# A change to a kernel

A Trainium2 kernel in raw Bass. Each change is traced through the code before it is run; then its result is given, and at the end why.

## The inputs

From the reference program:

~~~python
D_MODEL = 1024
BATCH = 1
SEQ = 512
DEPTH = 2
DEC_BATCH = 8
DEC_SEQ = 8
PAST_LEN = 2048
PAGE_SIZE = 128
N_A = DEPTH // 2
N_B = DEPTH - N_A
CONV_WIDTH = 31
D_FF = 4 * D_MODEL
PLE_DIM = 256
N_HEADS = 8
QK_NOPE = 128
QK_ROPE = 64
V_HEAD = 128
KV_LORA = 512
Q_LORA = 768
ROPE_THETA = 10000.0
Q_BLOCK = 128
EPS = 1e-6
SM_SCALE = (QK_NOPE + QK_ROPE) ** -0.5
kernel_name = 'yoco_conformer_mla_decoder_step'
_drawn_inputs = setup_inputs
def setup_inputs(seed: int = 0) -> dict:
    key = jax.random.key(seed)
    ks = iter(jax.random.split(key, 48))
    def nrm(shape, scale):
        return jax.random.normal(next(ks), shape, jnp.float32) * scale
    def gain(shape):
        return 1.0 + nrm(shape, 0.05)
    n_pages = PAST_LEN // PAGE_SIZE
    n_used = DEC_BATCH * n_pages
    n_phys = n_used + n_used // 4
    page_table = jax.random.permutation(next(ks), n_phys)[:n_used].reshape(DEC_BATCH, n_pages).astype(jnp.int32)
    return {
        'x_prompt': nrm((BATCH, SEQ, D_MODEL), 1.0),
        'x_sample': nrm((DEC_BATCH, DEC_SEQ, D_MODEL), 1.0),
        'state_conv': nrm((N_A, DEC_BATCH, CONV_WIDTH - 1, D_MODEL), 1.0),
        'cache_kv_latent': nrm((n_phys, PAGE_SIZE, KV_LORA), 1.0),
        'cache_k_rope': nrm((n_phys, PAGE_SIZE, QK_ROPE), 1.0),
        'page_table': page_table,
        'p_prompt': nrm((DEPTH, BATCH, SEQ, PLE_DIM), 1.0),
        'p_sample': nrm((DEPTH, DEC_BATCH, DEC_SEQ, PLE_DIM), 1.0),
        'norm_mix_pre': gain((DEPTH, D_MODEL)),
        'norm_mix_post': gain((DEPTH, D_MODEL)),
        'norm_ff_pre': gain((DEPTH, D_MODEL)),
        'norm_ff_post': gain((DEPTH, D_MODEL)),
        'conv_pw1': nrm((N_A, D_MODEL, 2 * D_MODEL), D_MODEL ** -0.5),
        'conv_dw': nrm((N_A, CONV_WIDTH, D_MODEL), CONV_WIDTH ** -0.5),
        'conv_dw_bias': nrm((N_A, D_MODEL), 0.01),
        'conv_ln_g': gain((N_A, D_MODEL)),
        'conv_ln_b': nrm((N_A, D_MODEL), 0.01),
        'conv_pw2': nrm((N_A, D_MODEL, D_MODEL), D_MODEL ** -0.5),
        'kv_in_norm': gain((D_MODEL,)),
        'w_dkv': nrm((D_MODEL, KV_LORA + QK_ROPE), D_MODEL ** -0.5),
        'kv_norm': gain((KV_LORA,)),
        'w_uk': nrm((KV_LORA, N_HEADS, QK_NOPE), KV_LORA ** -0.5),
        'w_uv': nrm((KV_LORA, N_HEADS, V_HEAD), KV_LORA ** -0.5),
        'w_dq': nrm((N_B, D_MODEL, Q_LORA), D_MODEL ** -0.5),
        'q_norm': gain((N_B, Q_LORA)),
        'w_uq': nrm((N_B, Q_LORA, N_HEADS * (QK_NOPE + QK_ROPE)), Q_LORA ** -0.5),
        'w_o': nrm((N_B, N_HEADS * V_HEAD, D_MODEL), (N_HEADS * V_HEAD) ** -0.5),
        'w_up': nrm((DEPTH, D_MODEL, D_FF), D_MODEL ** -0.5),
        'w_down': nrm((DEPTH, D_FF, D_MODEL), D_FF ** -0.5),
        'ple_proj': nrm((DEPTH, PLE_DIM, D_MODEL), PLE_DIM ** -0.5),
        'ple_gate': nrm((DEPTH, D_MODEL, D_MODEL), D_MODEL ** -0.5),
    }
def setup_inputs(seed=0):
    import zlib
    import numpy as np
    out = dict(_drawn_inputs(seed))
    spreads = {}
    factors = {'conv_dw_bias': 2.947, 'conv_ln_b': 6.042}
    for name, (base, spread) in spreads.items():
        noise = np.random.default_rng([zlib.crc32(name.encode()), seed]).standard_normal(out[name].shape)
        drawn = base * np.exp(spread * noise) if base else spread * noise
        out[name] = __import__('jax').numpy.asarray(drawn.astype(out[name].dtype))
    for name, factor in factors.items():
        out[name] = (out[name] * factor).astype(out[name].dtype)
    return out
~~~

## The kernel

This version passes the check below. Parts that the changes do not touch are left out, as marked.

~~~python
from contextlib import ExitStack
import numpy as np
import concourse.bass as bass
from concourse import mybir
F32 = mybir.dt.float32
F32R = mybir.dt.float32r
I32 = mybir.dt.int32
ACT = mybir.ActivationFunctionType
ALU = mybir.AluOpType
AX = mybir.AxisListType
P = 128
D = 1024
KT = D // P
TP, TS = 512, 64
T = TP + TS
H = T // 2
NS, TQ = 8, 8
CW = 31
FF = 4 * D
FC = 4
NCH = FF // P // FC
PLE = 256
NH, DN, DR, DV = 8, 128, 64, 128
CL, QL = 512, 768
PAGES, PAGE = 16, 128
EPS = 1e-6
SCALE = (DN + DR) ** -0.5
NEG = -1e30
RING, WRING = 4, 2
SLOT = 4 * (CL + DR)
WSLOT = 2048
VP = TP + CW - 1
VSQ = TQ + CW - 1
VW = VP + NS * VSQ
class Order:
    def __init__(self, keys):
        self.at = {k: n + 1 for n, k in enumerate(keys)}
    def __call__(self, *key):
        return self.at[key]
# ... lines 40 to 44 left out
PARTS, KIND = [], []
# ... lines 46 to 53 left out
LANDED = [16 * sum(PARTS[g % RING:g + 1:RING]) for g in range(len(PARTS))]
# ... lines 55 to 88 left out
BANKS = 4
# ... lines 90 to 98 left out
def decoder_step(nc, io):
    with ExitStack() as ctx:
        def sb(name, shape, dt=F32):
            return ctx.enter_context(nc.sbuf_tensor(name, shape, dt))
        def sem(name):
            return ctx.enter_context(nc.semaphore(name))
        bank = [ctx.enter_context(nc.psum_tensor(f"bank{i}", [P, 512], F32)) for i in range(8)]
        X = sb("X", [P, KT, T])
        AH, AL = sb("AH", [P, KT, T], F32R), sb("AL", [P, KT, T], F32R)
        BH, BL = sb("BH", [P, FC, T], F32R), sb("BL", [P, FC, T], F32R)
        Y = sb("Y", [P, KT, T])
        RAW = sb("RAW", [P, RING, SLOT])
        WH, WL = sb("WH", [P, WRING, WSLOT], F32R), sb("WL", [P, WRING, WSLOT], F32R)
        R1, R2 = sb("R1", [P, 2, H]), sb("R2", [P, 2, H])
        acc, sq = sb("acc", [P, 2, H]), sb("sq", [P, 2, H])
        scaled, prod = sb("scaled", [P, 2, H]), sb("prod", [P, 2, H])
        root = sb("root", [P, 2, H])
        ident, ones = sb("ident", [P, P]), sb("ones", [P, P])
# ... lines 117 to 120 left out
        S = sb("S", [P, 8064])
        V = S[:, 0:KT * VW].rearrange("p (m c) -> p m c", m=KT)
        v0 = KT * VW
        state_out = S[:, v0:v0 + 1024].rearrange("p (b c) -> p b c", b=2)
        x_stage = S[:, v0:v0 + D]
        taps_stage = RAW[:, 2, 0:D]
        state_stage = RAW[:, 3, 0:2 * D].rearrange("p (g n) -> p g n", g=2)
        yflat = Y[:, :, :].rearrange("p m t -> p (m t)")
        p_stage = S[:, 0:5 * PLE].rearrange("p (b c) -> p b c", b=5)
        QR = S[:, 0:2304].rearrange("p (j t) -> p j t", j=4)
# ... lines 131 to 141 stand in the diff
        vn = root[:, :, :].rearrange("p a b -> p (a b)")[:, 0:TP]
        ukT = acc[:, :, :].rearrange("p a b -> p (a b)")[:, 0:TP]
        PB = [prod[:, :, :].rearrange("p a b -> p (a b)")[:, 0:TP],
              scaled[:, :, :].rearrange("p a b -> p (a b)")[:, 0:TP]]
# ... lines 146 to 152 stand in the diff
        consts, ones_set, vecs, x_in, x_stage_in = sem("consts"), sem("ones_set"), sem("vecs"), sem("x_in"), sem("x_stage_in")
        turned, unturned = sem("turned"), sem("unturned")
        sq_done, acc_done, sum_done, root_done, rstd_done = (sem("sq_done"), sem("acc_done"), sem("sum_done"),
                                                             sem("root_done"), sem("rstd_done"))
        row_step = sem("row_step")
        a_hi, a_lo, x_done, sc_done = sem("a_hi"), sem("a_lo"), sem("x_done"), sem("sc_done")
        xg_done, y_out = sem("xg_done"), [sem("y_out0"), sem("y_out1")]
        out_sem = sem("out_sem")
# ... lines 161 to 166 left out
        conv_step, v_done, gate_sig = sem("conv_step"), sem("v_done"), sem("gate_sig")
# ... lines 168 to 172 left out
        relu_done, sq_relu, u_hi, u_lo = sem("relu_done"), sem("sq_relu"), sem("u_hi"), sem("u_lo")
# ... lines 174 to 180 left out
        def unit_end(phase, h):
            last = {"pw1": 2, "pw2": 2, "dkv": 1, "dq": 2, "uq": 2, "wo": 2, "gate0": 2, "gate1": 2,
# ... lines 183 to 186 left out
        read_before = {"sw": "pw1", "ff0": "pw2", "kv": "gate0", "mx": "dkv", "cq": "dq", "ff1": "wo"}
        gain_of = {"x0": "mix_pre0", "ff0": "ff_pre0", "g0": None, "kv": "kv_in", "mx": "mix_pre1",
                   "cq": "q_norm", "ff1": "ff_pre1", "g1": None, "sw": None}
        tokens = [(b * P, P) for b in range(4)] + [(TP, TS)]
        SLABS = {n: s for n, s, *_ in PHASES}
# ... lines 192 to 198 stand in the diff
                return x_done, XU(*key)
            if st == "sw":
                return sw_val, KT * h + m + 1
            return (ck_val, 4 * h + m + 1) if st == "ck" else (a_lo, A(*key))
        kvt_done, kvt_used = sem("kvt_done"), sem("kvt_used")
        v_mm, v_used, uk_mm, uk_used, ql_mm, ql_used = (sem("v_mm"), sem("v_used"), sem("uk_mm"), sem("uk_used"),
                                                        sem("ql_mm"), sem("ql_used"))
# ... lines 206 to 217 stand in the diff
        block = ctx.enter_context(nc.Block())
        def cache_loads(sp):
            g0 = RAW0["cache"]
            with sp.Fori(0, NS) as i:
                sp.dma_start(table[:], io["page_table"][bass.ds(i, 1), :]).then_inc(table_in, 16)
                sp.wait_ge(table_in, 16)
                sp.sem_clear(table_in)
                for j in range(RING):
                    pages = [sp.value_load(table[0:1, 4 * j + q:4 * j + q + 1], min_val=0,
                                           max_val=io["cache_kv_latent"].shape[0] - 1) for q in range(4)]
                    sp.wait_ge(pe_read_raw, 1 + j + RING * i)
                    sp.wait_ge(ones_set, 1)
# ... lines 230 to 240 stand in the diff
        def _(sp):
            def put(g, parts, dst_slot, i=None, per=0):
                for dst, src in parts:
                    sp.dma_start(dst, src).then_inc(landed[g % RING], 16)
            def slot(g, a, b):
                return RAW[:, g % RING, a:b]
            def cols(w, kt, c0, n):
                return w.rearrange("(k p) n -> p k n", p=P)[:, :, c0:c0 + n] if kt else None
            def free(g, i=0):
                kind, j = KIND[g - RING]
                if kind == "cache":
                    sp.wait_ge(pe_read_raw, 4 + j + 1)
# ... lines 253 to 263 left out
            def mlp(layer, phase):
                up = io["w_up"][layer].rearrange("(k p) (c n) -> p c k n", p=P, n=256)
                down = io["w_down"][layer].rearrange("(c k p) n -> p c k n", p=P, k=FC)
                g0, d0 = RAW0[phase], DENSE0[phase]
# ... lines 268 to 344 left out
            for j in range(6):
# ... lines 346 to 349 left out
                for n, h in enumerate(heads):
                    sp.dma_start(dst[:, :, n * (e1 - e0):(n + 1) * (e1 - e0)], uq[:, :, h, e0:e1])\
                        .then_inc(landed[g % RING], 16)
            for j in range(4):
                g = RAW0["kvh"] + j
                free(g)
                for n, w in enumerate((io["w_uk"], io["w_uv"])):
                    sp.dma_start(slot(g, 1024 * n, 1024 * n + 1024).rearrange("p (k n) -> p k n", k=4),
                                 w.rearrange("(k p) h n -> p k (h n)", p=P)[:, :, 256 * j:256 * j + 256])\
# ... lines 359 to 365 stand in the diff
                free(g)
                sp.dma_start(slot(g, 0, WSLOT).rearrange("p (k n) -> p k n", k=4),
                             io["w_uv"].rearrange("(k p) h n -> p k (h n)", p=P)[:, :, 512 * j:512 * j + 512])\
                    .then_inc(landed[g % RING], 16)
            dense("wo", io["w_o"][0], KT, 256)
            sp.wait_ge(a_lo, A("o", 1, NH - 1))
            load_p(1)
# ... lines 373 to 378 stand in the diff
            g, k, j = dense_slabs[d]
            return 1024 if (k, j) == ("dkv", 2) else floats.get(k, 2048)
        def landed_at(d):
            g = dense_slabs[d][0]
            return landed[g % RING], LANDED[g]
# ... lines 384 to 389 left out
        def _(act):
# ... lines 391 to 468 left out
            for h in range(2):
# ... lines 470 to 473 left out
                for m in range(KT):
# ... lines 475 to 478 left out
                    nc.scalar.activation(prod[:, n % 2, :], scaled[:, SC("sw", h, m) % 2, :], ACT.Sigmoid,
                                         bias=gain("ln_b", m), scale=gain("ln_g", m)).then_inc(sw_sig, 1)
# ... lines 481 to 495 left out
            def mlp(layer):
# ... lines 497 to 517 left out
                for e in range(4):
                    kt, part = e // 2, e % 2
# ... lines 520 to 592 left out
            for hd in range(NH):
# ... lines 594 to 599 left out
                def exp(qb):
# ... lines 601 to 605 left out
                    nc.scalar.activation(PB[n % 2][:, 0:w], bank[4 + n % 2][:, 0:w], ACT.Exp, scale=SCALE,
                                         bias=tiny[:, c + 1:c + 2], accum_out=tiny[:, c + 2:c + 3]).then_inc(s_exp, 1)
# ... lines 608 to 624 left out
                pt(2)
                pt(3)
                act.wait_ge(pv_mm, hd + 1)
# ... lines 628 to 643 stand in the diff
            for hd in range(NH):
                if hd % 4 == 0:
                    hi(DENSE0["uv"] + hd // 4 + 1)
                act.wait_ge(uv_mm, hd + 1)
                nc.scalar.activation(AH[:, hd, TP:T], bank[hd % 4][:, 0:TS], ACT.Copy).then_inc(a_hi, 1)
# ... lines 649 to 667 left out
        def _(pool):
# ... lines 669 to 673 left out
            def add(st, h, m, src, own=True):
# ... lines 675 to 684 left out
                else:
                    pool.wait_ge(acc_done, ACC(st, h, m - 1))
                    nc.gpsimd.tensor_tensor(acc[:, h, :], acc[:, h, :], src, ALU.add).then_inc(acc_done, 1)
            def scale(st, h, m, src):
# ... lines 689 to 693 left out
                    pool.wait_ge(s, v)
                nc.gpsimd.tensor_tensor(scaled[:, SC(st, h, m) % 2, :], src, R2[:, h, :], ALU.mult).then_inc(sc_done, 1)
# ... lines 696 to 703 stand in the diff
                for m in range(KT):
                    add("x0", h, m, None)
            pool.wait_ge(unturned_v, 13)
            pool.wait_ge(unturned_a, 13)
            with pool.Fori(0, 2) as i:
                for j in range(4):
# ... lines 710 to 712 left out
                    nc.gpsimd.tensor_tensor(vm[:, 0, CW - 1:CW - 1 + H], scaled[:, 0, :], prod[:, 0, :], ALU.mult)\
                        .then_inc(v_done, 1)
# ... lines 715 to 788 left out
            nc.gpsimd.tensor_copy(CS[:, :, :], CK[:, :, TP:T]).then_inc(cs_done, 1)
            lo_steps("uq")
            lo_steps("kvh")
            lo_steps("uv")
# ... lines 793 to 806 stand in the diff
            def link(ins):
                steps[0] += 1
                ins.then_inc(dve_step, 1)
                dve.wait_ge(dve_step, steps[0])
# ... lines 811 to 926 left out
            def mlp(layer):
# ... lines 928 to 944 left out
                for e in range(4):
                    kt, part = e // 2, e % 2
# ... lines 947 to 1007 left out
            def rotate(n, t):
                dve.wait_ge(rot_done, n + 1)
                for b, c0, c1 in ((6, 0, TP), (7, TP, T)):
                    nc.vector.tensor_tensor(flat["prod"][:, c0:c1], bank[b][:, 0:c1 - c0], SIN[:, c0:c1], ALU.mult)\
                        .then_inc(rope_step, 1)
                nc.vector.tensor_tensor(t, t, COS, ALU.mult).then_inc(rope_step, 1)
                dve.wait_ge(rope_step, 4 * n + 3)
                nc.vector.tensor_tensor(t, t, flat["prod"][:, 0:T], ALU.add).then_inc(rope_step, 1)
# ... lines 1016 to 1018 left out
            for n, (h, m) in enumerate(pairs + pairs[:8]):
                u = UNIT0["uq"] + n
                dve.wait_ge(unit_done, u + 1)
                dst = half(Y, m, h) if n < 16 else half(QR, m, h)
                nc.vector.tensor_copy(dst, bank[u % BANKS][:, 0:H]).then_inc(bank_free, 1)
# ... lines 1024 to 1032 stand in the diff
                dve.wait_ge(v_mm, hd + 1)
                if hd:
                    dve.wait_ge(pv_mm, hd)
# ... lines 1036 to 1039 left out
                nc.vector.tensor_copy(ukT, bank[2][:, 0:CL]).then_inc(uk_used, 1)
# ... lines 1041 to 1044 left out
                def top(qb):
# ... lines 1046 to 1055 left out
                def norm(qb):
# ... lines 1057 to 1061 left out
                    nc.vector.tensor_scalar(PB[n % 2][:, 0:w], PB[n % 2][:, 0:w], tiny[:, c + 3:c + 4], None,
                                            ALU.mult).then_inc(p_ready, 1)
# ... lines 1064 to 1068 left out
                top(3)
                norm(2)
                norm(3)
                dve.wait_ge(a_hi, A("o", 0, hd))
                nc.vector.tensor_tensor(AL[:, hd, 0:TP], bank[7][:, 0:TP], AH[:, hd, 0:TP].bitcast(F32), ALU.subtract)\
# ... lines 1074 to 1123 stand in the diff
            for hd in range(NH):
                dve.wait_ge(a_hi, A("o", 1, hd))
                nc.vector.tensor_tensor(AL[:, hd, TP:T], bank[hd % 4][:, 0:TS], AH[:, hd, TP:T].bitcast(F32),
                                        ALU.subtract).then_inc(a_lo, 1)
# ... lines 1128 to 1136 left out
        def _(pe):
            def three(out, wsl, hl, first, last, kslices):
                (wh, wl), (xh, xl) = wsl, hl
                nc.tensor.matmul(out, wh, xh, start=first, stop=False)
                nc.tensor.matmul(out, wh, xl, start=False, stop=False)
                return nc.tensor.matmul(out, wl, xh, start=False, stop=last)
# ... lines 1143 to 1198 left out
                    ins = nc.tensor.transpose(dst[:, 0:NG], flat["prod"][0:NG, 0:P], ident[0:NG, 0:NG])
# ... lines 1200 to 1236 left out
            for e, (m, g) in enumerate(STATES):
# ... lines 1238 to 1240 left out
                for q in range(4):
                    if m is None:
                        rows = V[:, 4 * g + q, TP:VP]
                    else:
                        a = VP + (4 * g + q) * VSQ + TQ
                        rows = V[:, m, a:a + CW - 1]
# ... lines 1247 to 1255 left out
            def mlp(layer):
# ... lines 1257 to 1284 left out
                for e in range(4):
                    kt, part = e // 2, e % 2
# ... lines 1287 to 1318 left out
            for j in range(6):
# ... lines 1320 to 1333 left out
                if j < 5:
# ... lines 1335 to 1339 left out
                    for c in range(4):
                        nc.tensor.transpose(bank[4][0:n, c * P:(c + 1) * P], CK[:, c, t0:t0 + n], ident[:, :])
                    nc.tensor.transpose(bank[5][0:n, 0:DR], KR[0:DR, t0:t0 + n], ident[0:DR, 0:DR])\
                        .then_inc(kv_turned, 1)
            pe.wait_ge(bank_free, freed(u - 1))
            for j in range(4):
# ... lines 1346 to 1354 stand in the diff
            for hd in range(NH):
                d = DENSE0["kvh"] + hd // 2
                slot = RAW[:, (RAW0["kvh"] + hd // 2) % RING]
# ... lines 1358 to 1392 left out
                def scores(qb):
                    n, w = 4 * hd + qb, (qb + 1) * P
                    if n >= 2:
                        pe.wait_ge(s_exp, n - 1)
                    r0 = DR * (hd % 2)
                    q = slice(qb * P, (qb + 1) * P)
                    dst = bank[4 + n % 2][:, 0:w]
                    nc.tensor.matmul(dst, Y[:, hd, q], kT[:, 0:w], start=True, stop=False)
                    nc.tensor.matmul(dst, QR[r0:r0 + DR, hd // 2, q], KR[r0:r0 + DR, 0:w], start=False, stop=True)\
                        .then_inc(s_mm, 1)
                def turn(qb):
                    n = 4 * hd + qb
                    pe.wait_ge(p_ready, n + 1)
                    if n:
                        pe.wait_ge(pt_used, n)
                    for k in range(qb + 1):
                        ins = nc.tensor.transpose(bank[6][:, k * P:(k + 1) * P], PB[n % 2][:, k * P:(k + 1) * P],
                                                  ident[:, :])
                    ins.then_inc(pt_mm, 1)
# ... lines 1412 to 1426 left out
                                           start=k == 0, stop=k == 3)
                ins.then_inc(pv_mm, 1)
# ... lines 1429 to 1490 stand in the diff
                if hd % 4 == 0:
                    slab_ready(d)
# ... lines 1493 to 1521 left out
_OUTS = [("y_prompt", (1, TP, D)), ("y_sample", (NS, TQ, D)), ("new_conv_prompt", (1, 1, CW - 1, D)),
         ("new_conv_sample", (1, NS, CW - 1, D)), ("new_kv_prompt", (1, TP, CL)), ("new_kr_prompt", (1, TP, DR)),
         ("new_kv_sample", (NS, TQ, CL)), ("new_kr_sample", (NS, TQ, DR))]
def shape_constants():
# ... lines 1526 to 1533 stand in the diff
    ang = (pos[None, :] * freqs.astype(np.float32)[:, None]).astype(np.float32)
    c[:, 320:320 + T] = np.tile(np.cos(ang), (P // hd, 1))
    c[:, 896:896 + T] = np.tile(np.sin(ang), (P // hd, 1))
# ... lines 1537 to 1541 left out
def kernel(**inputs):
# ... lines 1543 to 1545 left out
    arrays, io = {}, {}
    for name in _INS:
        a = np.ascontiguousarray(inputs[name])
        arrays[f"in_{name}"] = a
        io[name] = nc.dram_tensor(f"in_{name}", a.shape, mybir.dt.from_np(a.dtype), kind="ExternalInput").ap()
    arrays["in_consts"] = shape_constants()
    io["consts"] = nc.dram_tensor("in_consts", (P, 1600), F32, kind="ExternalInput").ap()
    for name, shape in _OUTS:
        io[name] = nc.dram_tensor(f"out_{name}", shape, F32, kind="ExternalOutput").ap()
# ... lines 1555 to 1557 left out
~~~

## The check

Each version is built for the chip and then run in the instruction-level simulator with its race detector on. The run must end, and the outputs must be finite and agree with the reference within bounds. A version can fail by a data race, a semaphore race, a deadlock, NaN or inf, wrong values, a read of memory that it has not written, or a refusal by the build. The simulator fills memory that was never written with NaN and refuses most reads of bytes that still belong to an earlier tile.

## Change 1, to the kernel above

~~~diff
--- before.py
+++ after.py
@@ -131,11 +131,11 @@
         KR = S[:, 2304:2880]
         QLAT = S[:, 2880:4928].rearrange("p (c q) -> p c q", c=4)
         CS = S[:, 4928:5184].rearrange("p (c t) -> p c t", c=4)
-        QRS = S[0:DR, 5184:5696]
+        QRS = S[:, 5184:5696]
         CK = S[:, 5696:8000].rearrange("p (c t) -> p c t", c=4)
         PT = S[:, 5696:7744].rearrange("p (k q) -> p k q", k=4)
-        KTS = S[:, 5696:6976].rearrange("p (b c) -> p b c", b=2)
-        PS = S[:, 6976:8064].rearrange("p (k q) -> p k q", k=17)
+        SPT = S[:, 5696:5952].rearrange("p (k q) -> p k q", k=4)
+        OUT, OUTN = S[0:64, 5952:6464], S[0:64, 6464:6976]
         COS, SIN, ROT = S[:, 2880:3456], S[:, 3456:4032], S[:, 4032:4160]
         kv_stage = S[:, 4160:4736]
         kT = sq[:, :, :].rearrange("p a b -> p (a b)")[:, 0:TP]
@@ -146,7 +146,7 @@
         flat = {n: t[:, :, :].rearrange("p a b -> p (a b)") for n, t in
                 (("prod", prod), ("scaled", scaled), ("sq", sq), ("root", root), ("acc", acc))}
         cmask = R2[:, :, :].rearrange("p a b -> p (a b)")[:, 0:P]
-        nmask = R2[:, :, :].rearrange("p a b -> p (a b)")[0:TQ, P:P + 64]
+        nmask = R2[:, :, :].rearrange("p a b -> p (a b)")[0:64, P:P + TQ]
         landed = [sem(f"landed{i}") for i in range(RING)]
         hi_done, lo_done, w_used, pe_read_raw = sem("hi_done"), sem("lo_done"), sem("w_used"), sem("pe_read_raw")
         unit_done, bank_free = sem("unit_done"), sem("bank_free")
@@ -192,7 +192,9 @@
         KR_STEP = 7
         STATES = [(m, g) for m in range(KT) for g in range(2)] + [(None, 0), (None, 1)]
         NORM_OF = {"sw": "lv"}
-        SM = 13
+        SM = Order([("mask",), ("new_top",)] + [(w, j) for j in range(4) for w in ("top", "bias", "sum", "out")]
+                   + [("recip",), ("scale",)])
+        NSM = len(SM.at)
         def scaled_read(key):
             st, h, m = key
             if st in ("y0", "m0", "y1", "m1"):
@@ -206,12 +208,13 @@
         s_mm, s_masked, s_max, s_exp, s_rec, p_ready = (sem("s_mm"), sem("s_masked"), sem("s_max"), sem("s_exp"),
                                                         sem("s_rec"), sem("p_ready"))
         pt_mm, pt_used, pv_mm = sem("pt_mm"), sem("pt_used"), sem("pv_mm")
-        table_in, page_mm, page_c, page_r, qk_mm, new_in, new_nat, new_nat_c = (
-            sem("table_in"), sem("page_mm"), sem("page_c"), sem("page_r"), sem("qk_mm"), sem("new_in"),
-            sem("new_nat"), sem("new_nat_c"))
-        sm_step, max_t, max_b, den_b, prob, out_mm, lat_out = (sem("sm_step"), sem("max_t"), sem("max_b"),
-                                                               sem("den_b"), sem("prob"), sem("out_mm"), sem("lat_out"))
-        new_mm, dve_step = sem("new_mm"), sem("dve_step")
+        table_in, page_mm, key_hi, key_lo, score_mm, new_in, q_hi, q_lo = (
+            sem("table_in"), sem("page_mm"), sem("key_hi"), sem("key_lo"), sem("score_mm"), sem("new_in"), sem("q_hi"),
+            sem("q_lo"))
+        new_mm, new_nat, new_nat_c, sm_step, exp_done, spt_mm, spt_c, out_mm, lat_out = (
+            sem("new_mm"), sem("new_nat"), sem("new_nat_c"), sem("sm_step"), sem("exp_done"), sem("spt_mm"),
+            sem("spt_c"), sem("out_mm"), sem("lat_out"))
+        dve_step, dup_set, seen, qsr_zero = sem("dve_step"), sem("dup_set"), sem("seen"), sem("qsr_zero")
         qrs_mm, qrs_c, uv_mm, y_turned, y_copied_v, y_copied_a = (sem("qrs_mm"), sem("qrs_c"), sem("uv_mm"),
                                                                   sem("y_turned"), sem("y_copied_v"), sem("y_copied_a"))
         table = sb("table", [1, PAGES], I32)
@@ -230,11 +233,12 @@
                     if j == 0:
                         sp.wait_ge(lo_done, DENSE0["kvh"] + 4)
                     for q in range(4):
-                        dst = RAW[:, (g0 + j) % RING, 576 * q:576 * q + 576].rearrange("p (a c) -> p a c", a=1)
-                        sp.dma_start(dst[:, :, 0:CL],
+                        dst = RAW[:, (g0 + j) % RING].rearrange("p (a c) -> p a c", a=1)
+                        sp.dma_start(dst[:, :, q * CL:(q + 1) * CL],
                                      io["cache_kv_latent"].rearrange("n p c -> p n c")[:, bass.ds(pages[q], 1)])\
                             .then_inc(landed[(g0 + j) % RING], 16)
-                        sp.dma_start(dst[:, :, CL:CL + DR],
+                        r = 4 * CL + DR * (q // 2 + 2 * (q % 2))
+                        sp.dma_start(dst[:, :, r:r + DR],
                                      io["cache_k_rope"].rearrange("n p c -> p n c")[:, bass.ds(pages[q], 1)])\
                             .then_inc(landed[(g0 + j) % RING], 16)
         @block.sync
@@ -359,7 +363,7 @@
                         .then_inc(landed[g % RING], 16)
             sp.wait_ge(sc_done, SC("cq", 1, 5))
             sp.dma_start(cmask, io["consts"][:, 128:256]).then_inc(consts, 16)
-            sp.dma_start(nmask, io["consts"][0:TQ, 256:320]).then_inc(consts, 16)
+            sp.dma_start(nmask, io["consts"][0:64, 256:264]).then_inc(consts, 16)
             cache_loads(sp)
             for j in range(2):
                 g = RAW0["uv"] + j
@@ -373,6 +377,18 @@
             mlp(1, "mlp1")
             ple(1, "ple1")
             dense("gate1", io["ple_gate"][1], KT, 256)
+        scratch = flat["acc"]
+        NK, NKR = scratch[:, 0:32].rearrange("p (c t) -> p c t", c=4), scratch[0:DR, 32:40]
+        SN, PN = scratch[0:64, 64:72], scratch[0:64, 72:80]
+        TOP, NM, ALPHA, PSUMS, SUMQ = (scratch[0:64, 80 + 8 * k:88 + 8 * k] for k in range(5))
+        QS = flat["prod"][:, 0:256].rearrange("p (c q) -> p c q", c=4)
+        QSR = flat["prod"][:, 256:384].rearrange("p (r q) -> p r q", r=2)
+        NEWC, NPT = flat["sq"][0:TQ, 0:CL], flat["root"][0:TQ, 0:64]
+        SP = flat["scaled"][0:64, 0:512]
+        rope_bank = bank[3][:, 0:256].rearrange("p (a b) -> p a b", a=4)
+        DUP = flat["sq"][:, 0:256].rearrange("p (e c) -> p e c", e=2)
+        def col(t, j):
+            return t[:, j:j + 1]
         dense_slabs = [(g, k, j) for g, (k, j) in enumerate(KIND) if k != "cache"]
         floats = {"ple0": 2048, "ple1": 2048, "uq": 1536}
         def slab_size(d):
@@ -628,16 +644,55 @@
                 if hd == 0:
                     act.wait_ge(unit_done, unit_end("uq", 1))
                 nc.scalar.activation(AH[:, hd, 0:TP], bank[7][:, 0:TP], ACT.Copy).then_inc(a_hi, 1)
-            with act.Fori(0, NS) as i:
-                for kt in range(16):
-                    act.wait_ge(page_mm, kt + 1 + 16 * i)
-                    act.wait_ge(qk_mm, kt + 1 + 16 * i)
-                    nc.scalar.activation(KTS[:, kt % 2, 0:CL], bank[4 + kt % 2][:, 0:CL], ACT.Copy).then_inc(page_c, 1)
-                act.wait_ge(new_nat, 1 + i)
-                nc.scalar.activation(flat["sq"][0:TQ, 0:CL], bank[3][0:TQ, 0:CL], ACT.Copy).then_inc(new_nat_c, 1)
-                act.wait_ge(sm_step, 11 + SM * i)
-                nc.scalar.activation(PS[:, 0:16, :], PS[:, 0:16, :], ACT.Exp, scale=SCALE).then_inc(prob, 1)
-                nc.scalar.activation(PS[0:TQ, 16, :], PS[0:TQ, 16, :], ACT.Exp, scale=SCALE).then_inc(prob, 1)
+            def key(c, n):
+                act.wait_ge(page_mm, c + 1 + 5 * n)
+                if c == 0:
+                    act.wait_ge(score_mm, n + 1)
+                dst, src = (BH[:, c, 0:TP], bank[4 + c][:, 0:TP]) if c < 4 else (BH[:, :, TP:T], rope_bank)
+                nc.scalar.activation(dst, src, ACT.Copy).then_inc(key_hi, 1)
+            def queries(i):
+                act.wait_ge(new_in, 5 + 5 * i)
+                act.wait_ge(score_mm, 1 + 4 * i)
+                nc.scalar.activation(AH[:, 0:4, TP:T], QS, ACT.Copy).then_inc(q_hi, 1)
+                nc.scalar.activation(AH[:, 4:6, TP:T], QSR, ACT.Copy).then_inc(q_hi, 1)
+            def new_values(i):
+                act.wait_ge(new_nat, 2 + i)
+                nc.scalar.activation(NEWC, bank[4][0:TQ, 0:CL], ACT.Copy).then_inc(new_nat_c, 1)
+            def slab(j, i, last):
+                act.wait_ge(sm_step, SM("bias", j) + NSM * i)
+                nc.scalar.activation(SP, bank[0][0:64, :], ACT.Exp, scale=SCALE, bias=col(NM, j), accum_out=col(PSUMS, j))\
+                    .then_inc(exp_done, 1)
+                if j == 0:
+                    nc.scalar.activation(PN, SN, ACT.Exp, scale=SCALE, bias=col(NM, 0), accum_out=col(PSUMS, 4))\
+                        .then_inc(exp_done, 1)
+                else:
+                    nc.scalar.activation(col(ALPHA, j), col(NM, j - 1), ACT.Exp, scale=-1.0, bias=col(NM, j))\
+                        .then_inc(exp_done, 1)
+                if not last:
+                    for c in range(3):
+                        key(c, j + 1 + 4 * i)
+                act.wait_ge(spt_mm, j + 1 + 4 * i)
+                act.wait_ge(pe_read_raw, 4 + j + 4 * i)
+                nc.scalar.activation(SPT, bank[1][:, 0:256].rearrange("p (k q) -> p k q", k=4), ACT.Copy)\
+                    .then_inc(spt_c, 1)
+                if j == 0:
+                    nc.scalar.activation(NPT, bank[1][0:TQ, 256:320], ACT.Copy).then_inc(spt_c, 1)
+                if not last:
+                    for c in range(3, 5):
+                        key(c, j + 1 + 4 * i)
+            def sequence(i, last):
+                for j in range(4):
+                    slab(j, i, last and j == 3)
+                if not last:
+                    queries(i + 1)
+                    new_values(i + 1)
+            queries(0)
+            for c in range(5):
+                key(c, 0)
+            new_values(0)
+            with act.Fori(0, NS - 1) as i:
+                sequence(i, False)
+            sequence(NS - 1, True)
             act.wait_ge(lat_out, 1 + NS)
             hi(DENSE0["uv"])
             nc.scalar.activation(BH[:, :, 0:TP], QLAT[:, :, :], ACT.Copy).then_inc(b_hi, 1)
@@ -696,8 +751,8 @@
             nc.gpsimd.memset(ones[:], 1.0).then_inc(ones_set, 1)
             nc.gpsimd.memset(eps[:], EPS).then_inc(ones_set, 1)
             nc.gpsimd.memset(V[:, :, 0:CW - 1], 0.0).then_inc(ones_set, 1)
-            for s, n in ((bank_free, BANKS), (w_used, WRING), (v_done, 3), (u_lo, 2), (qk_mm, 2), (page_c, 2),
-                         (page_r, 2), (lat_out, 1)):
+            for s, n in ((bank_free, BANKS), (w_used, WRING), (v_done, 3), (u_lo, 2), (key_lo, 5), (score_mm, 1), (new_nat, 1),
+                         (lat_out, 1)):
                 pool.sem_inc(s, n)
             lo(0)
             for h in range(2):
@@ -793,14 +848,6 @@
             lo_steps("wo")
             after_mixer("y1", "x3")
             mlp(1)
-        scratch = flat["acc"]
-        NK, NKR = scratch[:, 0:32].rearrange("p (c t) -> p c t", c=4), scratch[0:DR, 32:40]
-        MX0, MX1, MB = scratch[:, 64:128], scratch[:, 128:192], scratch[:, 192:256]
-        LS, LI, SN = scratch[:, 256:320], scratch[:, 320:384], scratch[0:TQ, 384:448]
-        MROW, DIAG = scratch[0:64, 448:449], scratch[0:64, 450:514]
-        QS = flat["prod"][:, 0:256].rearrange("p (c q) -> p c q", c=4)
-        QSR = flat["prod"][0:DR, 256:320]
-        NEWC = flat["sq"][0:TQ, 0:CL]
         @block.vector
         def _(dve):
             steps = [0]
@@ -1024,9 +1071,12 @@
             dve.wait_ge(bank_free, freed(UNIT0["uq"] + 23))
             for j in range(4):
                 rotate(1 + j, QR[:, j, :])
+            for e in range(2):
+                for r in range(2):
+                    nc.vector.tensor_copy(DUP[:, e, DR * r:DR * r + DR], ident[:, DR * e:DR * e + DR]).then_inc(dup_set, 1)
             dve.wait_ge(qrs_mm, 1)
             nc.vector.tensor_copy(QRS.rearrange("p (s h t) -> p h s t", s=NS, h=NH),
-                                  bank[5][0:DR, 0:512].rearrange("p (h s t) -> p h s t", s=NS, h=NH)).then_inc(qrs_c, 1)
+                                  bank[5][:, 0:512].rearrange("p (h s t) -> p h s t", s=NS, h=NH)).then_inc(qrs_c, 1)
             dve.wait_ge(consts, 48)
             dve.wait_ge(kv_out, 32 * 5)
             for hd in range(NH):
@@ -1074,50 +1124,80 @@
                     .then_inc(a_lo, 1)
             dve.wait_ge(cs_done, 1)
             dve.wait_ge(ql_used, NH)
-            with dve.Fori(0, NS) as i:
-                dve.wait_ge(lat_out, 1 + i)
+            def gather(i):
+                dve.wait_ge(new_nat, i + 1)
                 nc.vector.tensor_copy(NK, CS[:, :, bass.ds(TQ * i, TQ)]).then_inc(new_in, 1)
                 nc.vector.tensor_copy(NKR, KR[0:DR, bass.ds(TP + TQ * i, TQ)]).then_inc(new_in, 1)
                 nc.vector.tensor_copy(QS, QLAT[:, :, bass.ds(64 * i, 64)]).then_inc(new_in, 1)
-                nc.vector.tensor_copy(QSR, QRS[:, bass.ds(64 * i, 64)]).then_inc(new_in, 1)
-                for kt in range(16):
-                    dve.wait_ge(page_mm, kt + 1 + 16 * i)
-                    dve.wait_ge(qk_mm, kt + 1 + 16 * i)
-                    nc.vector.tensor_copy(KTS[0:DR, kt % 2, CL:CL + P], bank[6 + kt % 2][0:DR, 0:P]).then_inc(page_r, 1)
-                def step(n, ins):
-                    ins.then_inc(sm_step, 1)
+                for r in range(2):
+                    rows = slice(DR * r, DR * r + DR)
+                    nc.vector.tensor_copy(QSR[rows, r, :], QRS[rows, bass.ds(64 * i, 64)]).then_inc(new_in, 1)
+            def queries(i):
+                dve.wait_ge(q_hi, 2 + 2 * i)
+                nc.vector.tensor_tensor(AL[:, 0:4, TP:T], QS, AH[:, 0:4, TP:T].bitcast(F32), ALU.subtract)\
+                    .then_inc(q_lo, 1)
+                nc.vector.tensor_tensor(AL[:, 4:6, TP:T], QSR, AH[:, 4:6, TP:T].bitcast(F32), ALU.subtract)\
+                    .then_inc(q_lo, 1)
+            def key(c, n):
+                dve.wait_ge(key_hi, c + 1 + 5 * n)
+                dst, part, src = (BL[:, c, 0:TP], BH[:, c, 0:TP], bank[4 + c][:, 0:TP]) if c < 4 else \
+                    (BL[:, :, TP:T], BH[:, :, TP:T], rope_bank)
+                nc.vector.tensor_tensor(dst, src, part.bitcast(F32), ALU.subtract).then_inc(key_lo, 1)
+            def step(ins):
+                ins.then_inc(sm_step, 1)
+            def new_top(i):
                 dve.wait_ge(new_mm, 1 + i)
-                step(1, nc.vector.tensor_tensor(SN, bank[2][0:TQ, 0:64], nmask, ALU.add))
-                dve.wait_ge(qk_mm, 16 + 2 + 16 * i)
-                for b, mx in ((0, MX0), (1, MX1)):
-                    step(2 + b, nc.vector.tensor_reduce(mx, bank[b][:, 0:512].rearrange("p (k q) -> p q k", q=64), AX.X,
-                                                        ALU.max))
-                dve.wait_ge(sm_step, 3 + SM * i)
-                step(4, nc.vector.tensor_tensor(MX0, MX0, MX1, ALU.max))
-                dve.wait_ge(sm_step, 4 + SM * i)
-                step(5, nc.vector.tensor_tensor(MX0[0:TQ], MX0[0:TQ], SN, ALU.max))
-                dve.wait_ge(max_t, 1 + i)
-                step(6, nc.vector.tensor_reduce(MROW, bank[6][0:64, 0:P], AX.X, ALU.max))
-                dve.wait_ge(sm_step, 6 + SM * i)
-                step(7, nc.vector.tensor_scalar(DIAG, ident[0:64, 0:64], MROW, None, ALU.mult))
-                dve.wait_ge(max_b, 1 + i)
-                step(8, nc.vector.tensor_copy(MB, bank[7][:, 0:64]))
-                dve.wait_ge(sm_step, 8 + SM * i)
-                for b in range(2):
-                    step(9 + b, nc.vector.tensor_tensor(
-                        PS[:, 8 * b:8 * b + 8, :], bank[b][:, 0:512].rearrange("p (k q) -> p k q", q=64),
-                        MB.rearrange("p (a q) -> p a q", a=1).to_broadcast([P, 8, 64]), ALU.subtract))
-                step(11, nc.vector.tensor_tensor(PS[0:TQ, 16, :], SN, MB[0:TQ], ALU.subtract))
-                dve.wait_ge(prob, 2 + 2 * i)
-                step(12, nc.vector.tensor_reduce(LS, PS[:, 0:16, :].rearrange("p k q -> p q k"), AX.X, ALU.add))
-                dve.wait_ge(den_b, 1 + i)
-                step(13, nc.vector.reciprocal(LI, bank[6][:, 0:64]))
-                dve.wait_ge(sm_step, 13 + SM * i)
+                step(nc.vector.tensor_tensor(SN, bank[3][0:64, 256:264], nmask, ALU.add))
+                dve.wait_ge(sm_step, SM("mask") + NSM * i)
+                step(nc.vector.tensor_reduce(col(TOP, 4), SN, AX.X, ALU.max))
+            def slab(j, i, last):
+                if j == 3 and not last:
+                    gather(i + 1)
+                dve.wait_ge(score_mm, j + 2 + 4 * i)
+                step(nc.vector.tensor_reduce(col(TOP, j), bank[0][0:64, :], AX.X, ALU.max))
+                dve.wait_ge(sm_step, SM("top", j) + NSM * i)
+                if j == 0:
+                    step(nc.vector.tensor_scalar(col(NM, 0), col(TOP, 0), col(TOP, 4), -SCALE, ALU.max, ALU.mult))
+                else:
+                    step(nc.vector.tensor_scalar(col(NM, j), col(TOP, j), -SCALE, col(NM, j - 1), ALU.mult, ALU.min))
+                if not last:
+                    for c in range(5):
+                        key(c, j + 1 + 4 * i)
+                    if j == 3:
+                        queries(i + 1)
+                dve.wait_ge(exp_done, 2 * j + 2 + 8 * i)
+                if j == 0:
+                    step(nc.vector.tensor_tensor(col(SUMQ, 0), col(PSUMS, 0), col(PSUMS, 4), ALU.add))
+                    dve.wait_ge(pe_read_raw, 5 + j + 4 * i)
+                    step(nc.vector.tensor_copy(OUT, bank[2][0:64, :]))
+                else:
+                    step(nc.vector.tensor_scalar(col(SUMQ, j), col(SUMQ, j - 1), col(ALPHA, j), col(PSUMS, j),
+                                                 ALU.mult, ALU.add))
+                    dve.wait_ge(pe_read_raw, 5 + j + 4 * i)
+                    dve.wait_ge(sm_step, SM("sum", j) + NSM * i)
+                    step(nc.vector.scalar_tensor_tensor(out=OUT, in0=OUT, scalar=col(ALPHA, j), in1=bank[2][0:64, :],
+                                                        op0=ALU.mult, op1=ALU.add))
+            def sequence(i, last):
+                for j in range(4):
+                    slab(j, i, last and j == 3)
+                step(nc.vector.reciprocal(col(SUMQ, 4), col(SUMQ, 3)))
+                dve.wait_ge(sm_step, SM("recip") + NSM * i)
+                step(nc.vector.tensor_scalar(OUTN, OUT, col(SUMQ, 4), None, ALU.mult))
+                if not last:
+                    new_top(i + 1)
                 dve.wait_ge(out_mm, 1 + i)
-                nc.vector.tensor_tensor(QLAT[:, :, bass.ds(64 * i, 64)],
-                                        bank[3][:, 0:256].rearrange("p (c q) -> p c q", c=4),
-                                        LI.rearrange("p (a q) -> p a q", a=1).to_broadcast([P, 4, 64]), ALU.mult)\
-                    .then_inc(lat_out, 1)
+                nc.vector.tensor_copy(QLAT[:, :, bass.ds(64 * i, 64)],
+                                      bank[6][:, 0:256].rearrange("p (c q) -> p c q", c=4)).then_inc(lat_out, 1)
+            nc.vector.memset(QSR, 0.0).then_inc(qsr_zero, 1)
+            dve.wait_ge(qsr_zero, 1)
+            gather(0)
+            queries(0)
+            for c in range(5):
+                key(c, 0)
+            new_top(0)
+            with dve.Fori(0, NS - 1) as i:
+                sequence(i, False)
+            sequence(NS - 1, True)
             dve.wait_ge(b_hi, 9)
             nc.vector.tensor_tensor(BL[:, :, 0:TP], QLAT[:, :, :], BH[:, :, 0:TP].bitcast(F32), ALU.subtract)\
                 .then_inc(b_lo, 1)
@@ -1346,9 +1426,10 @@
                 rot(1 + j, QR[:, j, :])
             pe.wait_ge(rope_step, 20)
             pe.wait_ge(kv_staged, 10)
+            pe.wait_ge(dup_set, 4)
             for h in range(NH):
                 e = h % 2
-                ins = nc.tensor.matmul(bank[5][0:DR, h * TS:(h + 1) * TS], ident[:, e * DR:(e + 1) * DR],
+                ins = nc.tensor.matmul(bank[5][:, h * TS:(h + 1) * TS], DUP[:, e, :],
                                        QR[:, h // 2, TP:T], start=True, stop=True)
             ins.then_inc(qrs_mm, 1)
             pe.wait_ge(qrs_c, 1)
@@ -1429,62 +1510,95 @@
             pe.wait_ge(a_lo, A("o", 0, NH - 1))
             pe.wait_ge(ql_used, NH)
             g0 = RAW0["cache"]
-            with pe.Fori(0, NS) as i:
-                pe.wait_ge(lat_out, 1 + i)
-                def page(kt):
-                    j, q = kt // 4, kt % 4
-                    if q == 0:
-                        pe.wait_ge(landed[(g0 + j) % RING], LANDED[g0 + j] + 128 * i)
-                    pe.wait_ge(page_c, kt + 1 + 16 * i)
-                    pe.wait_ge(page_r, kt + 1 + 16 * i)
-                    src = RAW[:, (g0 + j) % RING, q * 576:(q + 1) * 576]
-                    for c in range(4):
-                        nc.tensor.transpose(bank[4 + kt % 2][:, c * P:(c + 1) * P], src[:, c * P:(c + 1) * P], ident[:, :])
-                    nc.tensor.transpose(bank[6 + kt % 2][0:DR, 0:P], src[:, CL:CL + DR], ident[:, :]).then_inc(page_mm, 1)
-                def score(kt):
-                    pe.wait_ge(page_c, kt + 3 + 16 * i)
-                    pe.wait_ge(page_r, kt + 3 + 16 * i)
-                    dst = bank[kt // 8][:, (kt % 8) * 64:(kt % 8 + 1) * 64]
-                    for c in range(4):
-                        nc.tensor.matmul(dst, KTS[:, kt % 2, c * P:(c + 1) * P], QS[:, c, :],
-                                         start=c == 0, stop=False)
-                    nc.tensor.matmul(dst, KTS[0:DR, kt % 2, CL:CL + P], QSR, start=False,
-                                     stop=True).then_inc(qk_mm, 1)
-                page(0)
-                pe.wait_ge(new_in, 4 + 4 * i)
-                for kt in range(16):
-                    if kt < 15:
-                        page(kt + 1)
-                    score(kt)
+            def page_slab(j, c):
+                src = RAW[:, (g0 + j) % RING]
+                if c < 4:
+                    for q in range(4):
+                        ins = nc.tensor.transpose(bank[4 + c][:, q * P:(q + 1) * P],
+                                                  src[:, q * CL + c * P:q * CL + (c + 1) * P], ident[:, :])
+                else:
+                    for q in range(2):
+                        a = 4 * CL + q * P
+                        ins = nc.tensor.transpose(bank[3][:, q * P:(q + 1) * P], src[:, a:a + P], ident[:, :])
+                ins.then_inc(page_mm, 1)
+            def keys(j, i, cs):
+                if 0 in cs:
+                    pe.wait_ge(landed[(g0 + j) % RING], LANDED[g0 + j] + 128 * i)
+                for c in cs:
+                    pe.wait_ge(key_lo, c + 1 + 5 * j + 20 * i)
+                    if j == 0 and c == 2:
+                        pe.wait_ge(lat_out, 1 + i)
+                    if j == 1 and c == 0:
+                        pe.wait_ge(new_nat_c, 1 + i)
+                    page_slab(j, c)
+            def new_keys(i):
+                pe.wait_ge(new_in, 5 + 5 * i)
+                pe.wait_ge(key_lo, 10 + 20 * i)
+                dst = bank[3][0:64, 256:264]
                 for c in range(4):
-                    nc.tensor.matmul(bank[2][0:TQ, 0:64], NK[:, c, :], QS[:, c, :], start=c == 0,
-                                     stop=False)
-                nc.tensor.matmul(bank[2][0:TQ, 0:64], NKR, QSR, start=False, stop=True)\
-                    .then_inc(new_mm, 1)
+                    nc.tensor.matmul(dst, QS[:, c, :], NK[:, c, :], start=c == 0, stop=False)
+                nc.tensor.matmul(dst, QSR[0:DR, 0, :], NKR, start=False, stop=True).then_inc(new_mm, 1)
                 for c in range(4):
-                    ins = nc.tensor.transpose(bank[3][0:TQ, c * P:(c + 1) * P], NK[:, c, :], ident[:, :])
+                    ins = nc.tensor.transpose(bank[4][0:TQ, c * P:(c + 1) * P], NK[:, c, :], ident[:, :])
                 ins.then_inc(new_nat, 1)
-                pe.wait_ge(sm_step, 5 + SM * i)
-                nc.tensor.transpose(bank[6][:, 0:P], scratch[:, 64:192], ident[:, :]).then_inc(max_t, 1)
-                pe.wait_ge(sm_step, 7 + SM * i)
-                nc.tensor.matmul(bank[7][:, 0:64], ones[0:64, :], DIAG, start=True, stop=True).then_inc(max_b, 1)
-                pe.wait_ge(prob, 2 + 2 * i)
-                pe.wait_ge(new_nat_c, 1 + i)
+            def scores(j, i):
+                pe.wait_ge(key_lo, 10 + 5 * j + 20 * i)
+                if j == 0:
+                    pe.wait_ge(q_lo, 2 + 2 * i)
                 for c in range(4):
-                    dst = bank[3][:, c * 64:(c + 1) * 64]
-                    nc.tensor.matmul(dst, NEWC[:, c * P:(c + 1) * P], PS[0:TQ, 16, :], start=True, stop=False)
-                    for kt in range(16):
-                        src = RAW[:, (g0 + kt // 4) % RING, (kt % 4) * 576:(kt % 4 + 1) * 576]
-                        ins = nc.tensor.matmul(dst, src[:, c * P:(c + 1) * P], PS[:, kt, :], start=False, stop=kt == 15)
-                        if c == 3 and kt % 4 == 3 and kt < 15:
-                            ins.then_inc(pe_read_raw, 1)
+                    three(bank[0][0:64, 0:512], (AH[:, c, TP:T], AL[:, c, TP:T]), (BH[:, c, 0:TP], BL[:, c, 0:TP]),
+                          c == 0, False, None)
+                for r in range(2):
+                    ins = three(bank[0][0:64, 256 * r:256 * r + 256].rearrange("p (a b) -> p a b", a=4),
+                                (AH[:, 4 + r, TP:T], AL[:, 4 + r, TP:T]), (BH[:, :, TP:T], BL[:, :, TP:T]),
+                                False, r == 1, None)
+                ins.then_inc(score_mm, 1)
+            def turn(j, i):
+                pe.wait_ge(exp_done, (2 if j == 0 else 2 * j + 1) + 8 * i)
+                pe.sem_inc(seen, 1)
+                for k in range(4):
+                    ins = nc.tensor.transpose(bank[1][:, k * 64:(k + 1) * 64], SP[:, k * P:(k + 1) * P],
+                                              ident[0:64, 0:64])
+                if j == 0:
+                    ins = nc.tensor.transpose(bank[1][0:TQ, 256:320], PN, ident[0:64, 0:64])
+                ins.then_inc(spt_mm, 1)
+            def values(j, i):
+                pe.wait_ge(spt_c, (j + 2 if j else 2) + 5 * i)
+                dst = bank[2][0:64, 0:512]
+                if j == 0:
+                    pe.wait_ge(new_nat_c, 1 + i)
+                    pe.wait_ge(sm_step, SM("new_top") + NSM * i)
+                    nc.tensor.matmul(dst, NPT, NEWC, start=True, stop=False)
+                else:
+                    pe.wait_ge(sm_step, SM("out", j - 1) + NSM * i)
+                src = RAW[:, (g0 + j) % RING]
+                for k in range(4):
+                    ins = nc.tensor.matmul(dst, SPT[:, k, :], src[:, k * CL:(k + 1) * CL], start=j > 0 and k == 0,
+                                           stop=k == 3)
+                ins.then_inc(pe_read_raw, 1)
+            def sequence(i, last):
+                for j in range(4):
+                    scores(j, i)
+                    nj, ni = (j + 1, i) if j < 3 else (0, i + 1)
+                    if not (last and j == 3):
+                        keys(nj, ni, range(3))
+                    turn(j, i)
+                    if not (last and j == 3):
+                        keys(nj, ni, range(3, 5))
+                    values(j, i)
+                if not last:
+                    new_keys(i + 1)
+                pe.wait_ge(sm_step, SM("scale") + NSM * i)
+                pe.sem_inc(seen, 1)
+                for c in range(4):
+                    ins = nc.tensor.transpose(bank[6][:, c * 64:(c + 1) * 64], OUTN[:, c * P:(c + 1) * P],
+                                              ident[0:64, 0:64])
                 ins.then_inc(out_mm, 1)
-                pe.wait_ge(sm_step, 12 + SM * i)
-                nc.tensor.matmul(bank[6][:, 0:64], ones[:, :], LS, start=True, stop=False)
-                nc.tensor.matmul(bank[6][:, 0:64], ones[0:TQ, :], PS[0:TQ, 16, :], start=False, stop=True)\
-                    .then_inc(den_b, 1)
-                pe.wait_ge(out_mm, 1 + i)
-                pe.sem_inc(pe_read_raw, 1)
+            keys(0, 0, range(5))
+            new_keys(0)
+            with pe.Fori(0, NS - 1) as i:
+                sequence(i, False)
+            sequence(NS - 1, True)
             pe.wait_ge(b_lo, 9)
             for hd in range(NH):
                 d = DENSE0["uv"] + hd // 4
@@ -1526,8 +1640,8 @@
     c = np.zeros((P, 1600), np.float32)
     c[:, 0:P] = np.eye(P)
     c[:, P:2 * P] = np.where(np.arange(P)[None, :] <= np.arange(P)[:, None], 0.0, NEG)
-    new = np.where(np.arange(TQ)[:, None] <= np.arange(TQ)[None, :], 0.0, NEG)
-    c[0:TQ, 256:320] = np.tile(new, (1, NH))
+    new = np.where(np.arange(TQ)[None, :] <= np.arange(TQ)[:, None], 0.0, NEG)
+    c[0:64, 256:264] = np.tile(new, (NH, 1))
     hd = DR // 2
     freqs = (np.float32(1.0) / np.float32(10000.0) ** (np.arange(hd, dtype=np.float32) / np.float32(hd)))
     pos = np.concatenate([np.arange(TP), np.tile(PAGES * PAGE + np.arange(TQ), NS)]).astype(np.float32)
~~~

### Trace

1. Inventory, in diff order.
- Views: `QRS` becomes 128 partitions. `KTS`/`PS` go. `SPT` (S 5696:5952), `OUT` (5952:6464) and `OUTN` (6464:6976) come in.
- `nmask` becomes 64 rows by 8.
- `SM` becomes an `Order`. `NSM` = 2+16+2 = 20.
- New semaphores: key_hi, key_lo, score_mm, q_hi, q_lo, exp_done, spt_mm, spt_c, dup_set, seen, qsr_zero.
- SP: latents packed at 0:2048 of the slot, rope keys at 2048:2304 in order 0, 2, 1, 3. Mask load is 64x8.
- Scratch views in acc, prod, sq, root and scaled. `rope_bank` is bank 3, 0:256.
- ACT: queries, keys, new values, exponentials, probability copies.
- Pool: initial counts key_lo 5, score_mm 1, new_nat 1, lat_out 1.
- DVE: `DUP`, gather, low parts, running softmax, `lat_out`.
- PE: transposes into banks 3 to 7, scores in bank 0, turns in bank 1, values in bank 2, output transposes in bank 6.
- Host constants: `nmask` transposed.

2. Layout. SLOT = 4*(512+128) = 2560 if DR in its formula were 128, but `NH, DN, DR, DV = 8, 128, 64, 128`, so SLOT = 4*576 = 2304. The slab uses 2048+256 = 2304, which fits. `r` for q = 0,1,2,3 gives units 0,2,1,3. The first rope transpose therefore has page 0 on rows 0:64 and page 2 on rows 64:128; the second has pages 1 and 3. `QSR[rows, r, :]` is nonzero only on half r, so r=0 scores pages 0 and 1 into columns 0:256, and r=1 scores pages 2 and 3 into 256:512. Correct.

3. Could `QSR` hold NaN in its unwritten halves? `nc.vector.memset(QSR, 0.0)` comes first, and `dve.wait_ge(qsr_zero, 1)` orders it before gather. `QRS` on 128 partitions comes from `DUP`, whose four copies PE awaits by `dup_set`, 4. M = 128, and each head lands twice, on both halves. Closed.

4. The new mask is 64 rows (head, time) by 8 keys: `np.tile(new, (NH, 1))` is (64, 8), and key <= time stays open. It agrees with `bank[3][0:64, 256:264]`.

5. Prologue counts. PE `keys(0, 0, range(5))` asks key_lo >= 1..5, met by the initial 5, and at c=2 asks lat_out >= 1, met by the initial 1. DVE `gather(0)` asks new_nat >= 1, met. It gives new_in 5. ACT `queries(0)` asks new_in 5 and score_mm 1, and gives q_hi 2. ACT keys ask page_mm 1..5. DVE lows bring key_lo to 10. PE `new_keys(0)` asks new_in 5 and key_lo 10, writes bank 3 256:264 and bank 4, and brings new_nat to 2. ACT `new_values(0)` asks 2. All move.

6. Does `start=True` in new_keys at bank 3 spoil rope data? It clears bits, not data, as the Trainium skill's page PSUM — Partial Sum Buffer states, and key_lo 10 means both readers have finished with slab 0. No harm.

7. Slab 0 of sequence 0. `scores(0,0)` asks key_lo 10 and q_lo 2, then score_mm = 2. PE `keys(1,0,0..2)` asks key_lo 6..8 and new_nat_c 1, both reachable. DVE steps: mask 1, new_top 2, top 3, bias 4. ACT exp asks SM("bias",0) = 4, then exp_done 2. PE turn asks 2. ACT copies `SPT` after `pe_read_raw` 4, the value the loads also count from. Values ask spt_c 2 and sm_step 2, giving pe_read_raw 5. DVE `OUT` asks 5. No cycle here.

8. Could scores(1,0) overwrite bank 0 while ACT still exponentiates it? PE's earlier turn waited exp_done 2, set after that read. DVE's reduction precedes bias, hence exp. Bank 3's rope write for slab 1 (c=4) follows the same turn, so it also follows DVE's read of the new scores. Ordered.

9. Middle slabs. PE `scores(1,0)` asks key_lo 15, then keys(2,0) ask 11..15. Turn 1 asks exp_done 3, values ask spt_c 3 and SM("out",0) = 6. DVE at j=1: top 7, bias 8, sum 9, out 10. These repeat without a block for slab 2.

10. Slab 3 of sequence 0, first Fori trip. PE does `scores(3,0)`, then `nj, ni = (0, i + 1)`, so it calls `keys(0, 1, range(3))`. Slot landing for i=1 is 128 more increments. The freeing count `pe_read_raw, 1 + j + RING*i` at j=0, i=1 is 5, met by slab 0's values. Pages 0 and 1 of c pass on key_lo 21 and 22: initial 5 plus four slabs of five = 25. At c=2, `if j == 0 and c == 2: pe.wait_ge(lat_out, 1 + i)` with i=1 asks lat_out >= 2.

11. Who raises lat_out to 2? Pool gave 1. The only other printed increment is the DVE `QLAT` copy at the end of `sequence(0)`, behind `dve.wait_ge(out_mm, 1 + i)`, that is out_mm >= 1. That is raised by PE's `ins.then_inc(out_mm, 1)` at the end of `sequence(0)`, after turn(3), values(3) and new_keys(1), all behind the blocked wait in PE's stream. Might an omitted line add one more? ACT's final `act.wait_ge(lat_out, 1 + NS)` = 9 equals 1 plus eight sequences, so the accounting has no spare increment.

12. Could DVE reach the increment another way? DVE slab(3) does `gather(1)` (new_nat 2, met), top and bias, then key(2, 4) needs key_hi 23, which ACT gives only after page_mm 23, PE's blocked c=2 slab. ACT waits on page_mm there as well. All three stay stopped. Nothing in the cycle depends on timing.

13. Other places. In `scalar_tensor_tensor` only in1 is in PSUM. SPT/OUT/OUTN end at 6976, below 8064. `OUT` overlays old `CK`/`PT`, whose use ended with `cs_done` and the last pv_mm. `SM` order matches the DVE step order, with recip 19 and scale 20.

14. Weighing: no earlier race or unwritten read emerges in the printed lines before slab 3. The first certain failure is PE waiting for lat_out 2 before it can issue the output transposes that lead to it. The forecast is a deadlock in the first sequence.

Verdict before the run: it deadlocks (chance of passing: 3 in 100).

### Result

The version deadlocked.

~~~text
DeadlockException: Deadlock detected!
simulate(): machine quiescent with 22 timeline(s) still parked — deadlock:
  core 0 I-13894: parked on SemWait { wait: SyncWait { sync_type: semaphore, id: 198, ant_name: Some("lat_out"), wait_mode: sem_ge_reg, wait_value: None, wait_reg: Some("PE_tmp_13891") }, receive_overhead_ns: 29 }
  core 0 I-2127: parked on SemWait { wait: SyncWait { sync_type: semaphore, id: 183, ant_name: Some("page_mm"), wait_mode: sem_ge_reg, wait_value: None, wait_reg: Some("Activation_tmp_2124") }, receive_overhead_ns: 8 }
  core 0 I-3508: parked on SemWait { wait: SyncWait { sync_type: semaphore, id: 104, ant_name: Some("hi_done"), wait_mode: sem_ge_imm, wait_value: Some(66), wait_reg: None }, receive_overhead_ns: 35 }
[cut]
~~~

## Trying a fix

Steps 10 to 12 found it: PE's parked `lat_out` wait is the c == 2 wait, asking 2 while 1 stands; ACT's `page_mm` wait follows. Bank 6 next needs that guard in slab 1, since `new_keys` already separates slab 0 from the output transposes.

~~~diff
--- before.py
+++ after.py
@@ -1527,5 +1527,5 @@
                 for c in cs:
                     pe.wait_ge(key_lo, c + 1 + 5 * j + 20 * i)
-                    if j == 0 and c == 2:
+                    if j == 1 and c == 2:
                         pe.wait_ge(lat_out, 1 + i)
                     if j == 1 and c == 0:
~~~

Slab 0 of the next sequence passes on `key_lo`. `new_keys(i + 1)` then waits for both readers of bank 6, and the outputs follow. `keys(1, i + 1, ...)` asks `lat_out` >= 2 + i, which the copy of sequence i supplies. No cycle remains in the recounted streams, and the last sequence has no next slab. The risk is a race or wrong values past the old stop, in lines that never ran or are left out. Chance of passing: 85 in 100.

The patched version passed the check.

The passing run confirms that the moved `lat_out` wait ends the deadlock, and no second fault appeared; the patched version was not run on a chip. The patch cures the fault. It keeps the change's early `keys(0, i + 1, ...)`, and the wait still stands before the first overwrite of bank 6 after the output transposes. Nothing is given up, and no other place to mend shows.

## Why change 1 failed

The deciding rule comes from the code: a wait must not precede, in its own stream, what its increment depends on. Before the change `pe.wait_ge(lat_out, 1 + i)` stood at the head of trip i, after the whole of trip i - 1 with its `out_mm`. A chip would hang too (not run); the Trainium skill's Debugging Trainium Hangs page lists unsatisfiable waits as a cause.

The trace in hindsight. The forecast was right, with the real cause. Steps 10 to 12 decided it, and the passing run bears them out. One aside is false: step 7 calls `pe_read_raw` 4 "the value the loads also count from"; the cache loads wait for `1 + j + RING * i`, which starts at 1, as step 10 uses. The result settles step 11's doubt about an unprinted extra increment: none came. The claims of steps 7, 8 and 9 about progress before slab 3 fit the parked `lat_out` wait, and the patched version got past it without a race.

To carry over. When a software-pipelined loop issues the next sequence's work early, check each buffer-reuse wait in it with the advanced index: its increment must not depend on instructions that come later in the waiting engine's own stream.
